# A change to a kernel

A Trainium2 kernel in Tile for eight cores. Each change is traced through the code before it is run; then its result is given, and at the end why.

## The inputs

From the reference program:

~~~python
D_MODEL = 1024
BATCH = 1
SEQ = 512
DEPTH = 2
N_MIXERS = 4
RMS_EPS = 1e-6
LN_EPS = 1e-5
SSD_EXPAND = 2
SSD_D_INNER = SSD_EXPAND * D_MODEL
SSD_HEAD_DIM = 64
SSD_N_HEADS = SSD_D_INNER // SSD_HEAD_DIM
SSD_N_GROUPS = 8
SSD_HEADS_PER_GROUP = SSD_N_HEADS // SSD_N_GROUPS
SSD_D_STATE = 128
SSD_CONV = 4
SSD_CHUNK = 128
SSD_BC_DIM = SSD_N_GROUPS * SSD_D_STATE
SSD_CONV_DIM = SSD_D_INNER + 2 * SSD_BC_DIM
SSD_IN_DIM = SSD_D_INNER + SSD_CONV_DIM + SSD_N_HEADS
CONF_WIDTH = D_MODEL
CONF_KERNEL = 31
LRU_WIDTH = 1280
LRU_BLOCK = 256
LRU_N_BLOCKS = LRU_WIDTH // LRU_BLOCK
LRU_CONV = 4
LRU_C = 8.0
SGU_CHUNK = 128
SGU_FFN = 4 * D_MODEL
SGU_HALF = SGU_FFN // 2
SGU_GROUPS = 8
SGU_GROUP_DIM = SGU_HALF // SGU_GROUPS
FFN_HIDDEN = 2816
FFN_CONV = 3
kernel_name = 'hybrid_interleaved_ssd_conformer_rglru_gmlp'
_first_inputs = setup_float32
_narrow_inputs = setup_float32
~~~

The reference program's inputs, by name, type and shape, before any split over the cores:

~~~text
x: bfloat16 [1, 512, 1024]
norm_mix: bfloat16 [2, 1024]
norm_ffn: bfloat16 [2, 1024]
norm_final: bfloat16 [1024]
a_in_proj: bfloat16 [1, 1024, 6176]
a_conv_w: bfloat16 [1, 4, 4096]
a_conv_b: bfloat16 [1, 4096]
a_dt_bias: bfloat16 [1, 32]
a_log: bfloat16 [1, 32]
a_d_skip: bfloat16 [1, 32]
a_norm: bfloat16 [1, 2048]
a_out_proj: bfloat16 [1, 2048, 1024]
b_pw1_w: bfloat16 [1, 1024, 2048]
b_pw1_b: bfloat16 [1, 2048]
b_dw_w: bfloat16 [1, 31, 1024]
b_dw_b: bfloat16 [1, 1024]
b_ln_g: bfloat16 [1, 1024]
b_ln_b: bfloat16 [1, 1024]
b_pw2_w: bfloat16 [1, 1024, 1024]
b_pw2_b: bfloat16 [1, 1024]
c_in_w: bfloat16 [0, 1024, 2560]
c_in_b: bfloat16 [0, 2560]
c_conv_w: bfloat16 [0, 4, 1280]
c_conv_b: bfloat16 [0, 1280]
c_ga_w: bfloat16 [0, 5, 256, 256]
c_ga_b: bfloat16 [0, 5, 256]
c_gx_w: bfloat16 [0, 5, 256, 256]
c_gx_b: bfloat16 [0, 5, 256]
c_lambda: bfloat16 [0, 1280]
c_out_w: bfloat16 [0, 1280, 1024]
c_out_b: bfloat16 [0, 1024]
d_in_w: bfloat16 [0, 1024, 4096]
d_in_b: bfloat16 [0, 4096]
d_ln_g: bfloat16 [0, 2048]
d_ln_b: bfloat16 [0, 2048]
d_sp_w: bfloat16 [0, 8, 128, 128]
d_sp_b: bfloat16 [0, 8, 128]
d_out_w: bfloat16 [0, 2048, 1024]
d_out_b: bfloat16 [0, 1024]
f_up_w: bfloat16 [2, 1024, 5632]
f_conv_w: bfloat16 [2, 3, 5632]
f_conv_b: bfloat16 [2, 5632]
f_down_w: bfloat16 [2, 2816, 1024]
~~~

## The kernel

This version passes the check below.

~~~python
from concourse import mybir
import concourse.bass as bass
A = mybir.AluOpType
F = mybir.ActivationFunctionType
MESH = ("core_a", "core_b", "hbm")
def input_shard_spec():
    return {
        "a_out_proj": (None, MESH, None),
        "f_down_w": (None, MESH, None),
        "a_dt_bias": (None, MESH),
        "a_log": (None, MESH),
        "a_d_skip": (None, MESH),
        "a_norm": (None, MESH),
        "b_dw_w": (None, None, MESH),
        "b_dw_b": (None, MESH),
    }
def kernel(tc, ins, outs):
    nc = tc.nc
    bf, f32 = mybir.dt.bfloat16, mybir.dt.float32
    V, S, G, T = nc.vector, nc.scalar, nc.gpsimd, nc.tensor
    ds = bass.ds
    out = outs[0]
    GRP = [list(range(8))]
    W = 256
    x = ins["x"][0]
    pid = nc.partition_id()
    with tc.sbuf_pool(name="wp", bufs=1) as wp, tc.sbuf_pool(name="tp", bufs=2) as tp, \
            tc.psum_pool(name="pm", bufs=7) as pm, tc.psum_pool(name="pk", bufs=1) as pk, tc.manual_schedule():
        def wt(name, shape, dt=bf, tag=None):
            return wp.tile(shape, dt, name=name, tag=tag or name)
        def mm_ps():
            return pm.tile([128, 512], f32, name="mm")
        def sm_ps():
            return pm.tile([128, 512], f32, name="mm")
        def tr_ps():
            return pm.tile([128, 1024], bf, name="mm")
        def bc(ap, shape):
            return ap.to_broadcast(shape)
        xall = wt("xall", [128, 4, 1024], tag="shA")
        xt = [xall[:, i, :] for i in range(4)]
        xo = wt("xo", [64, 1024])
        nm_nat = wt("nm_nat", [10, 128])
        gbc = wt("gbc", [128, 1024])
        cv_nat = wt("cv_nat", [5, 512])
        p_nat = wt("p_nat", [83, 128])
        f_nat = wt("f_nat", [16, 352])
        al = wt("al", [128, 4])
        dtb = wt("dtb", [128, 4])
        dk = wt("dk", [128, 4])
        w_x = wt("w_x", [128, 8, 256], tag="shB0")
        w_b = wt("w_b", [128, 8, 128])
        w_c = wt("w_c", [128, 8, 128])
        w_z = wt("w_z", [128, 8, 256], tag="shB1")
        w_dt = wt("w_dt", [128, 8, 4])
        w_o = wt("w_o", [128, 2, 1024])
        w_up = [[wt(f"w_up0{v}", [128, 8, 352]) for v in range(2)], None]
        w_dn = [wt("w_dn0", [128, 3, 1024]), None]
        w_p2 = wt("w_p2", [128, 8, 1024])
        ident = wt("ident", [128, 128])
        identf = wt("identf", [32, 32], f32)
        ones = wt("ones", [128, 512])
        onesf = wt("onesf", [32, 128], f32)
        oinv = wt("oinv", [128, 128])
        U = wt("U", [128, 128])
        mneg = wt("mneg", [128, 128])
        mhalf = wt("mhalf", [128, 4], f32)
        V.memset(ones[:], 1.0)
        G.affine_select(out=ident[:], in_=ones[:, 0:128], pattern=[[-1, 128]], compare_op=A.is_equal,
                        fill=0.0, base=0, channel_multiplier=1)
        V.memset(p_nat[:], 0.0)
        V.memset(onesf[:], 1.0)
        V.memset(mhalf[:], -0.5)
        G.affine_select(out=U[:], in_=ones[:, 0:128], pattern=[[1, 128]], compare_op=A.is_ge,
                        fill=0.0, base=0, channel_multiplier=-1)
        V.memset(oinv[:], 1.0 / 1024.0)
        Q = nc.sync
        ip = ins["a_in_proj"][0]
        cw, cb_ = ins["a_conv_w"][0], ins["a_conv_b"]
        def wload(q, dst, src, c0, n):
            return q.dma_start(out=dst, in_=src[:, ds(c0, n)].rearrange("(t p) c -> p t c", p=128))
        for i in range(4):
            Q.dma_start(out=xt[i], in_=x[128 * i:128 * i + 128, :])
        S.dma_start(out=gbc[:], in_=ins["norm_mix"][0].partition_broadcast(128))
        G.dma_start(out=dtb[:], in_=ins["a_dt_bias"][0].partition_broadcast(128))
        G.dma_start(out=al[:], in_=ins["a_log"][0].partition_broadcast(128))
        G.dma_start(out=cv_nat[0:4, 256:384], in_=cw[:, ds(pid * 128 + 2048, 128)])
        G.dma_start(out=cv_nat[0:4, 384:512], in_=cw[:, ds(pid * 128 + 3072, 128)])
        G.dma_start(out=cv_nat[0:4, 0:256], in_=cw[:, ds(pid * 256, 256)])
        wload(Q, w_dt[:], ip, pid * 4 + 6144, 4)
        wload(Q, w_b[:], ip, pid * 128 + 4096, 128)
        wload(Q, w_c[:], ip, pid * 128 + 5120, 128)
        Q.dma_start(out=cv_nat[4:5, 0:256], in_=cb_[:, ds(pid * 256, 256)])
        Q.dma_start(out=cv_nat[4:5, 256:384], in_=cb_[:, ds(pid * 128 + 2048, 128)])
        Q.dma_start(out=cv_nat[4:5, 384:512], in_=cb_[:, ds(pid * 128 + 3072, 128)])
        wload(Q, w_x[:], ip, pid * 256 + 2048, 256)
        wload(Q, w_z[:], ip, pid * 256, 256)
        Q.dma_start(out=dk[:], in_=ins["a_d_skip"][0].partition_broadcast(128))
        Q.dma_start(out=nm_nat[0:8, :], in_=ins["norm_mix"][1].rearrange("(t p) -> t p", p=128))
        Q.dma_start(out=nm_nat[8:10, :], in_=ins["a_norm"][0].rearrange("(r p) -> r p", p=128))
        Q.dma_start(out=w_o[:], in_=ins["a_out_proj"][0].rearrange("(t p) c -> p t c", p=128))
        for b in range(2):
            Q.dma_start(out=xo[32 * b:32 * b + 32, :], in_=x[ds(pid * 32 + 256 * b, 32), :])
        def fcol(l, v, k):
            return 6 * v + 3 * l + k if k < 3 else 12 + 2 * v + l
        def ffn_loads(l):
            fu, fd = ins["f_up_w"][l], ins["f_down_w"][l]
            for v in range(2):
                wload(Q, w_up[l][v][:], fu, pid * 352 + 2816 * v, 352)
            Q.dma_start(out=w_dn[l][:, 0:2, :], in_=fd[0:256, :].rearrange("(t p) c -> p t c", p=128))
            Q.dma_start(out=w_dn[l][0:96, 2, :], in_=fd[256:352, :])
        ffn_loads(0)
        for v in range(2):
            for l in range(2):
                Q.dma_start(out=f_nat[6 * v + 3 * l:6 * v + 3 * l + 3, :], in_=ins["f_conv_w"][l][:, ds(pid * 352 + 2816 * v, 352)])
            Q.dma_start(out=f_nat[12 + 2 * v:14 + 2 * v, :], in_=ins["f_conv_b"][:, ds(pid * 352 + 2816 * v, 352)])
        Q.dma_start(out=p_nat[0:16, :], in_=ins["norm_ffn"].rearrange("l (t p) -> (l t) p", p=128))
        Q.dma_start(out=p_nat[16:24, :], in_=ins["norm_final"].rearrange("(t p) -> t p", p=128))
        Q.dma_start(out=p_nat[24:32, :], in_=ins["b_pw2_b"][0].rearrange("(t p) -> t p", p=128))
        Q.dma_start(out=p_nat[32:40, :], in_=ins["b_ln_g"][0].rearrange("(t p) -> t p", p=128))
        Q.dma_start(out=p_nat[40:48, :], in_=ins["b_ln_b"][0].rearrange("(t p) -> t p", p=128))
        Q.dma_start(out=p_nat[48:50, :], in_=ins["b_pw1_b"][0].rearrange("(v c) -> v c", v=2)[:, ds(pid * 128, 128)])
        Q.dma_start(out=p_nat[50:81, :], in_=ins["b_dw_w"][0])
        Q.dma_start(out=p_nat[82:83, :], in_=ins["b_dw_b"][:, :])
        Q.dma_start(out=w_p2[:], in_=ins["b_pw2_w"][0].rearrange("(t p) c -> p t c", p=128))
        NE = 9
        ex = {}
        for b in range(2):
            ex["ys", b] = wt(f"r_ys{b}", [128, 8, 256])
            ex["sq", b] = wt(f"r_sq{b}", [128, 8, 32])
            ex["r1", b] = wt(f"r_r1{b}", [128, 8, 32], f32)
            ex["u1", b] = wt(f"r_u1{b}", [128, 8, 256])
            ex["f1", b] = wt(f"r_f1{b}", [128, 8, 256])
            ex["u2", b] = wt(f"r_u2{b}", [128, 8, 256])
            ex["cf", b] = wt(f"r_cf{b}", [128, 8, 32])
        bufs = list(ex.values())
        for b in range(2):
            ex["u3", b] = ex["u1", b]
            ex["f2", b] = ex["f1", b]
            ex["o", b] = ex["u2", b]
            ex["r3", b] = ex["r1", b]
        keys = list(ex)
        with tc.collective(replica_groups=GRP, shared_outs=[t_[:] for t_ in bufs], sems=len(keys)) as cc:
            sem = {k: cc.sems[i] for i, k in enumerate(keys)}
            def ag(key, src):
                n = cc.remote_dma_broadcast_einops(ex[key][:], src, remote_sem=sem[key], repeat="R p f -> S p R f")
                cc.wait_inc(sem[key], n, acquire=[ex[key][:]])
            def a2a(key, src):
                o = ex[key][:]
                n = cc.remote_dma_broadcast_einops(o, src, remote_sem=sem[key], rearrange="R p S f -> S p R f")
                cc.wait_inc(sem[key], n, acquire=[ex[key][:]])
            keep = pk.tile([128, 512], f32, name="keep")
            def warm(n):
                for _ in range(n):
                    T.matmul(keep[:], lhsT=ident[:], rhs=ones[:], start=True, stop=True)
            def run(main, *sides, every=1):
                sides = list(sides)
                for i, _ in enumerate(main):
                    if i % every == every - 1:
                        for sd_ in sides:
                            next(sd_, None)
                for sd_ in sides:
                    for _ in sd_:
                        pass
            def chain(*gens):
                for g_ in gens:
                    yield from g_
            def sums(p, lhs):
                for i, l_ in enumerate(lhs):
                    T.matmul(p[0:32, 0:1], lhsT=l_, rhs=ones[:, 0:1], start=(i == 0), stop=(i == len(lhs) - 1))
            def rstd_diag(p, scale, eps):
                v = tp.tile([32, 1], f32, name="rv")
                V.tensor_scalar(v[:], p[0:32, 0:1], scale, eps, A.mult, A.add)
                r = tp.tile([32, 1], f32, name="rr")
                G.tensor_tensor(r[:], v[:], mhalf[0:32, 0:1], A.pow)
                d_ = tp.tile([32, 32], f32, name="rd")
                V.tensor_scalar(d_[:], identf[:], r[:], None, A.mult)
                return d_
            def spread(p, d_):
                T.matmul(p[:, 32:64], lhsT=onesf[:], rhs=d_[:], start=True, stop=True)
                return p[:, 32:64]
            def k8(t_):
                return t_.rearrange("p (k e) -> p k e", k=8)
            def norm_steps(b, gcol, finish):
                sq = tp.tile([128, 8, 32], bf, name="nsq")
                S.activation(sq[:], h[b][:], F.Square)
                hg = tp.tile([128, 8, 32], f32, name="hg")
                G.tensor_tensor(hg[:], h[b][:], bc(gcol.unsqueeze(2), [128, 8, 32]), A.mult)
                yield
                p = sm_ps()
                sums(p, [sq[:, k, :] for k in range(8)])
                d_ = rstd_diag(p, 1.0 / 1024.0, 1e-6)
                yield
                r = spread(p, d_)
                u = tp.tile([128, 8, 32], bf, name="nu")
                V.tensor_tensor(u[:], hg[:], bc(r.unsqueeze(1), [128, 8, 32]), A.mult)
                finish(u)
                yield
            def send_u(key):
                def f(u):
                    ag(key, u[:].rearrange("p k e -> p (k e)"))
                return f
            def norm_late_steps(b, gcol, ukey, rkey):
                u = tp.tile([128, 8, 32], bf, name="nu")
                V.tensor_tensor(u[:], h[b][:], bc(gcol.unsqueeze(2), [128, 8, 32]), A.mult)
                ag((ukey, b), u[:].rearrange("p k e -> p (k e)"))
                sq = tp.tile([128, 8, 32], bf, name="nsq")
                S.activation(sq[:], h[b][:], F.Square)
                yield
                p = sm_ps()
                sums(p, [sq[:, k, :] for k in range(8)])
                d_ = rstd_diag(p, 1.0 / 1024.0, 1e-6)
                yield
                r = spread(p, d_)
                rs = tp.tile([128, 32], f32, name="nrs")
                V.tensor_copy(rs[:], r)
                ag((rkey, b), rs[:])
                yield
            def reduce8(key, n):
                p = sm_ps()
                rc = ex[key]
                for r in range(8):
                    T.matmul(p[:, 0:n], lhsT=ident[:], rhs=rc[:, r, :], start=(r == 0), stop=(r == 7))
                return p
            def uview(key):
                return ex[key][:].rearrange("p r (k e) -> p r k e", k=8)
            def resid_steps(key, b, gcol, finish):
                p = reduce8((key, b), 256)
                V.tensor_tensor(h[b][:], k8(p[:, 0:256]), h[b][:], A.add)
                yield from norm_steps(b, gcol, finish)
            rsy = {}
            def ssd_rstd_steps(b):
                q = sm_ps()
                sums(q, [ex["sq", b][:, i, :] for i in range(8)])
                d_ = rstd_diag(q, 1.0 / 2048.0, 1e-6)
                yield
                r = spread(q, d_)
                rsy[b] = tp.tile([128, 32], f32, name="rsy")
                V.tensor_copy(rsy[b][:], r)
                yield
            def ssd_resid_steps(b):
                p = reduce8(("ys", b), 256)
                yt2 = tp.tile([128, 8, 32], f32, name="yt2")
                V.tensor_tensor(yt2[:], k8(p[:, 0:256]), bc(rsy[b][:].unsqueeze(1), [128, 8, 32]), A.mult)
                V.tensor_tensor(h[b][:], h[b][:], yt2[:], A.add)
                yield from norm_late_steps(b, g_ffn[0], "u1", "r1")
            S.preload_act_table_set("natural_log_exp_and_others")
            u0all = wt("u0all", [128, 2, 8, 256], tag="shC")
            u0 = [u0all[:, b] for b in range(2)]
            ss0 = [wt(f"ss0{b}", [128, 2], f32) for b in range(2)]
            r0 = [wt(f"r0{b}", [128, 2], f32) for b in range(2)]
            junk = wt("junk", [128, 1024], tag="snd0")
            junkv = wt("junkv", [128, 1024], tag="snd1")
            S.activation(junk[:], xt[0], F.Square, accum_out=ss0[0][:, 0:1])
            V.scalar_tensor_tensor(junkv[:], xt[1], 1.0, xt[1], A.mult, A.mult, accum_out=ss0[0][:, 1:2])
            S.activation(junk[:], xt[2], F.Square, accum_out=ss0[1][:, 0:1])
            S.activation(junk[:], xt[3], F.Square, accum_out=ss0[1][:, 1:2])
            def rstd0(b):
                v0 = tp.tile([128, 2], f32, name="v0")
                V.tensor_scalar(v0[:], ss0[b][:], 1.0 / 1024.0, 1e-6, A.mult, A.add)
                G.tensor_tensor(r0[b][:], v0[:], mhalf[:, 0:2], A.pow)
            def scale_g(i):
                V.tensor_tensor(xt[i], xt[i], gbc[:], A.mult)
            def xpose(i):
                b = i // 2
                xg = wt(f"xg{i}", [128, 1024], tag=f"fdg{i % 2}")
                V.tensor_scalar(xg[:], xt[i], r0[b][:, i % 2:i % 2 + 1], None, A.mult)
                t2_ = [tr_ps(), tr_ps()]
                for k in range(8):
                    T.transpose(t2_[k // 4][:, 128 * (k % 4):128 * (k % 4) + 128], xg[:, 128 * k:128 * k + 128], ident[:])
                o = u0[b][:, :, 128 * (i % 2):128 * (i % 2) + 128]
                S.activation(o[:, 0:4, :], t2_[0][:, 0:512].rearrange("p (k s) -> p k s", k=4), F.Copy)
                V.tensor_copy(o[:, 4:8, :], t2_[1][:, 0:512].rearrange("p (k s) -> p k s", k=4))
            pdt = sm_ps()
            def dt_mm(c):
                b = c // 2
                for k in range(8):
                    T.matmul(pdt[:, 4 * c:4 * c + 4], lhsT=u0[b][:, k, 128 * (c % 2):128 * (c % 2) + 128],
                             rhs=w_dt[:, k, :], start=(k == 0), stop=(k == 7))
            rstd0(0)
            scale_g(0)
            scale_g(1)
            V.tensor_copy(identf[:], ident[0:32, 0:32])
            V.tensor_scalar(mneg[:], U[:], 30000.0, -30000.0, A.mult, A.add)
            warm(13)
            xpose(0)
            warm(2)
            xpose(1)
            rstd0(1)
            scale_g(2)
            scale_g(3)
            rawt = wt("rawt", [128, 4, 3 + 512])
            G.memset(rawt[:, :, 0:3], 0.0)
            wsel = [lambda k: w_x[:, k, 0:128], lambda k: w_x[:, k, 128:256], lambda k: w_b[:, k, :], lambda k: w_c[:, k, :]]
            def in_pair(b, i0):
                p = mm_ps()
                for e in range(2):
                    for k in range(8):
                        T.matmul(p[:, W * e:W * e + W], lhsT=wsel[i0 + e](k), rhs=u0[b][:, k, :], start=(k == 0), stop=(k == 7))
                V.tensor_copy(rawt[:, i0:i0 + 2, 3 + W * b:3 + W * b + W], p[:].rearrange("p (e t) -> p e t", e=2))
            cvp = wt("cvp", [128, 4, 5], f32)
            dg = wt("dg", [128, 16, 128])
            Dc = wt("Dc", [128, 2], f32)
            gn = wt("gn", [128, 10], f32)
            def conv_params():
                t1 = tr_ps()
                for i in range(4):
                    T.transpose(t1[:, 8 * i:8 * i + 5], cv_nat[:, 128 * i:128 * i + 128], ident[0:5, 0:5])
                V.tensor_copy(cvp[:], t1[:, 0:32].rearrange("p (i k) -> p i k", i=4)[:, :, 0:5])
                for i in (2, 3, 0, 1):
                    G.tensor_tensor(dg[:, 4 * i:4 * i + 4, :], bc(ident[:].unsqueeze(1), [128, 4, 128]),
                                    bc(cvp[:, i, 0:4].unsqueeze(2), [128, 4, 128]), A.mult)
            dt_mm(0)
            dt_mm(1)
            warm(3)
            xpose(2)
            warm(2)
            xpose(3)
            dt_mm(2)
            dt_mm(3)
            conv_params()
            ea = wt("ea", [128, 4], f32)
            S.activation(ea[:], al[:], F.Exp)
            dv = wt("dv", [128, 4, 4], f32)
            V.tensor_tensor(dv[:], pdt[:, 0:16].rearrange("p (c j) -> p c j", c=4),
                            bc(dtb[:].unsqueeze(1), [128, 4, 4]), A.add)
            dn = wt("dn", [128, 4, 4], f32)
            V.scalar_tensor_tensor(dn[:], dv[:], -1.0, dv[:], A.mult, A.min)
            de = wt("de", [128, 4, 4], f32)
            S.activation(de[:], dn[:], F.Exp)
            dl = wt("dl", [128, 4, 4], f32)
            S.activation(dl[:], de[:], F.Ln, bias=1.0)
            dts = wt("dts", [128, 4, 4], f32)
            V.scalar_tensor_tensor(dts[:], dv[:], 0.0, dl[:], A.max, A.add)
            dA = wt("dA", [128, 4, 4], f32)
            V.scalar_tensor_tensor(dA[:], dts[:], -1.0, bc(ea[:].unsqueeze(1), [128, 4, 4]), A.mult, A.mult)
            dh = wt("dh", [128, 16])
            V.tensor_copy(dh[:], dA[:].rearrange("p c j -> p (c j)"))
            in_pair(0, 2)
            nacs = wt("nacs", [128, 16], f32)
            Eall = wt("Eall", [128, 4, 4, 128], tag="shD")
            Ee = [Eall[:, c] for c in range(4)]
            Ll = [wt(f"Ll{c}", [128, 4, 128]) for c in range(4)]
            def decay(c):
                R = mm_ps()
                for j in range(4):
                    q = 4 * c + j
                    T.matmul(R[:, 128 * j:128 * j + 128], lhsT=bc(dh[:, q:q + 1], [128, 128]), rhs=U[:], start=True, stop=True)
                Rv = R[:].rearrange("p (j t) -> p j t", j=4)
                Rm = tp.tile([128, 4, 128], f32, name="Rm")
                for j in range(4):
                    V.scalar_tensor_tensor(Rm[:, j, :], Rv[:, j, :], nacs[:, 4 * c + j:4 * c + j + 1], mneg[:], A.add, A.add)
                if c > 0:
                    S.activation(Ee[c], Rv, F.Exp)
                S.activation(Ll[c][:], Rm[:], F.Exp)
            pac = sm_ps()
            T.matmul(pac[:, 0:16], lhsT=U[:], rhs=dh[:], start=True, stop=True)
            V.tensor_scalar(nacs[:], pac[:, 0:16], -1.0, None, A.mult)
            decay(0)
            decay(1)
            in_pair(0, 0)
            decay(2)
            decay(3)
            V.tensor_copy(Dc[0:64, :], dk[0:64, 0:4:2])
            V.tensor_copy(Dc[64:128, :], dk[64:128, 1:4:2])
            in_pair(1, 2)
            in_pair(1, 0)
            act = [[wt(f"xbc{i}{b}", [128, W]) for b in range(2)] for i in range(4)]
            zs = [wt(f"zs{b}", [128, 2, W]) for b in range(2)]
            def conv_pair(b, i0):
                p = mm_ps()
                for e in range(2):
                    i = i0 + e
                    for k in range(4):
                        T.matmul(p[:, W * e:W * e + W], lhsT=dg[:, 4 * i + k, :], rhs=rawt[:, i, W * b + k:W * b + k + W], start=(k == 0), stop=(k == 3))
                for e in range(2):
                    i = i0 + e
                    S.activation(act[i][b][:], p[:, W * e:W * e + W], F.Silu, bias=cvp[:, i, 4:5])
            def z_pair(b):
                p = mm_ps()
                for i in range(2):
                    for k in range(8):
                        T.matmul(p[:, W * i:W * i + W], lhsT=w_z[:, k, 128 * i:128 * i + 128], rhs=u0[b][:, k, :], start=(k == 0), stop=(k == 7))
                S.activation(zs[b][:], p[:].rearrange("p (e t) -> p e t", e=2), F.Silu)
            conv_pair(0, 2)
            conv_pair(0, 0)
            t0 = tr_ps()
            T.transpose(t0[:, 0:10], nm_nat[:], ident[0:10, 0:10])
            V.tensor_copy(gn[:], t0[:, 0:10])
            for t in range(2):
                V.tensor_scalar(w_o[:, t, :], w_o[:, t, :], gn[:, 8 + t:9 + t], None, A.mult)
            St = wt("St", [128, 4, 64], f32)
            state = {}
            def core_a(c):
                b, cs = c // 2, slice(128 * (c % 2), 128 * (c % 2) + 128)
                BT, CT = act[2][b][:, cs], act[3][b][:, cs]
                pcb = sm_ps()
                T.matmul(pcb[:, 0:128], lhsT=BT, rhs=CT, start=True, stop=True)
                ptx = tr_ps()
                if c < 3:
                    T.transpose(ptx[:, 256:384], BT, ident[:])
                T.transpose(ptx[:, 0:128], act[0][b][:, cs], ident[:])
                T.transpose(ptx[:, 128:256], act[1][b][:, cs], ident[:])
                cbm = tp.tile([128, 128], bf, name="cbm")
                S.activation(cbm[:], pcb[:, 0:128], F.Copy)
                M = tp.tile([128, 4, 128], bf, name="M")
                V.tensor_tensor(M[:], Ll[c][:], bc(cbm[:].unsqueeze(1), [128, 4, 128]), A.mult)
                xd = tp.tile([128, 4, 64], bf, name="xd")
                V.tensor_tensor(xd[:], ptx[:, 0:256].rearrange("p (j e) -> p j e", j=4),
                                bc(dts[:, c, :].unsqueeze(2), [128, 4, 64]), A.mult)
                CE = Bn = xw = None
                if c < 3:
                    Bn = tp.tile([128, 128], bf, name="Bn")
                    S.activation(Bn[:], ptx[:, 256:384], F.Copy)
                    xw = tp.tile([128, 4, 64], bf, name="xw")
                    V.tensor_tensor(xw[:], xd[:], bc(Ll[c][:, :, 127:128], [128, 4, 64]), A.mult)
                if c > 0:
                    CE = tp.tile([128, 4, 128], bf, name="CE")
                    V.tensor_tensor(CE[:], Ee[c], bc(CT.unsqueeze(1), [128, 4, 128]), A.mult)
                state[c] = (M, xd, CE, Bn, xw)
            def core_s(c):
                M, xd, CE, Bn, xw = state[c]
                pst = sm_ps()
                T.matmul(pst[:, 0:256], lhsT=Bn[:], rhs=xw[:].rearrange("p j e -> p (j e)"), start=True, stop=True)
                psv = pst[:, 0:256].rearrange("p (j e) -> p j e", j=4)
                Sb = tp.tile([128, 4, 64], bf, name="Sb")
                if c == 0:
                    V.tensor_copy(Sb[:], psv)
                    V.tensor_copy(St[:], psv)
                else:
                    sd_ = tp.tile([128, 4, 64], f32, name="sd")
                    V.tensor_tensor(sd_[:], St[:], bc(Ee[c][:, :, 127:128], [128, 4, 64]), A.mult)
                    V.tensor_tensor(Sb[:], sd_[:], psv, A.add)
                    if c < 2:
                        V.tensor_tensor(St[:], sd_[:], psv, A.add)
                state["S", c + 1] = Sb
            def core_y(c, pyv):
                cs = slice(128 * (c % 2), 128 * (c % 2) + 128)
                M, xd, CE, Bn, xw = state[c]
                for j in range(4):
                    o = pyv[64 * (j % 2):64 * (j % 2) + 64, j // 2, cs]
                    T.matmul(o, lhsT=xd[:, j, :], rhs=M[:, j, :], start=True, stop=(c == 0))
                    if c > 0:
                        T.matmul(o, lhsT=state["S", c][:, j, :], rhs=CE[:, j, :], start=False, stop=True)
            def y_out(b, pyv):
                snd = wt(f"s_ys{b}", [128, 8, 8, 32], tag=f"snd{b}")
                yg, sq = [], []
                for i in range(2):
                    yd = tp.tile([128, W], bf, name="yd")
                    V.scalar_tensor_tensor(yd[:], act[i][b][:], Dc[:, i:i + 1], pyv[:, i, :], A.mult, A.add)
                    g_ = tp.tile([128, W], bf, name=f"yg{i}")
                    V.tensor_tensor(g_[:], yd[:], zs[b][:, i, :], A.mult)
                    q_ = tp.tile([128, W], bf, name=f"ysq{i}")
                    S.activation(q_[:], g_[:], F.Square)
                    yg.append(g_)
                    sq.append(q_)
                sqs = tp.tile([128, W], bf, name="sqs")
                V.tensor_tensor(sqs[:], sq[0][:], sq[1][:], A.add)
                a2a(("sq", b), sqs[:].rearrange("p (s e) -> p s e", s=8))
                yield
                for d2 in range(4):
                    p = mm_ps()
                    for e in range(2):
                        d = 2 * d2 + e
                        for t in range(2):
                            T.matmul(p[:, W * e:W * e + W], lhsT=w_o[:, t, 128 * d:128 * d + 128], rhs=yg[t][:], start=(t == 0), stop=(t == 1))
                    o = snd[:, :, 2 * d2:2 * d2 + 2, :].rearrange("p s d e -> p d s e")
                    i_ = p[:].rearrange("p (d s e) -> p d s e", d=2, s=8)
                    if d2 % 2 == 0:
                        S.activation(o, i_, F.Copy)
                    else:
                        V.tensor_copy(o, i_)
                    if d2 == 3:
                        a2a(("ys", b), snd[:].rearrange("p s d e -> p s (d e)"))
                    yield
            core_a(0)
            core_a(1)
            z_pair(0)
            py0 = mm_ps()
            pyv0 = py0[:].rearrange("p (a t) -> p a t", a=2)
            core_s(0)
            core_y(0, pyv0)
            conv_pair(1, 2)
            core_y(1, pyv0)
            core_s(1)
            yo = y_out(0, pyv0)
            next(yo)
            conv_pair(1, 0)
            core_a(2)
            for _ in yo:
                pass
            core_a(3)
            yr = ssd_rstd_steps(0)
            next(yr)
            z_pair(1)
            pc = wt("pc", [128, 83], f32)
            t2 = tr_ps()
            T.transpose(t2[:, 0:83], p_nat[:], ident[0:83, 0:83])
            V.tensor_copy(pc[:], t2[:, 0:83])
            fc = wt("fc", [128, 3, 16], f32)
            t3 = tr_ps()
            for m in range(3):
                mp = 128 if m < 2 else 96
                T.transpose(t3[0:mp, 16 * m:16 * m + 16], f_nat[:, 128 * m:128 * m + mp], ident[0:16, 0:16])
            V.tensor_copy(fc[:, 0:2, :], t3[:, 0:32].rearrange("p (m k) -> p m k", m=2))
            V.tensor_copy(fc[0:96, 2, :], t3[0:96, 32:48])
            g_ffn = [pc[:, 0:8], pc[:, 8:16]]
            g_fin, p2b, lng, lnb = pc[:, 16:24], pc[:, 24:32], pc[:, 32:40], pc[:, 40:48]
            h = [wt(f"h{b}", [128, 8, 32], f32) for b in range(2)]
            t4 = tr_ps()
            for k in range(8):
                T.transpose(t4[:, 64 * k:64 * k + 64], xo[:, 128 * k:128 * k + 128], ident[0:64, 0:64])
            for b in range(2):
                V.tensor_copy(h[b][:], t4[:, 0:512].rearrange("p (k s) -> p k s", k=8)[:, :, 32 * b:32 * b + 32])
            next(yr)
            py1 = mm_ps()
            pyv1 = py1[:].rearrange("p (a t) -> p a t", a=2)
            core_s(2)
            core_y(2, pyv1)
            rs0 = ssd_resid_steps(0)
            next(rs0)
            core_y(3, pyv1)
            fdg = [wt(f"fdgd{l}", [128, 3, 3, 128], tag=f"fdg{l}") for l in range(2)]
            def make_fdg(l):
                for m in range(3):
                    mp = 128 if m < 2 else 96
                    V.tensor_tensor(fdg[l][0:mp, m], bc(ident[0:mp, :].unsqueeze(1), [mp, 3, 128]),
                                    bc(fc[0:mp, m, fcol(l, 0, 0):fcol(l, 0, 0) + 3].unsqueeze(2), [mp, 3, 128]), A.mult)
            yo = y_out(1, pyv1)
            next(yo)
            next(rs0)
            next(yo)
            next(yo)
            make_fdg(0)
            for _ in rs0:
                pass
            for _ in yo:
                pass
            w_p1 = wt("w_p1", [128, 2, 8, 128], tag="shD")
            w_p1a, w_p1g = w_p1[:, 0], w_p1[:, 1]
            p1 = ins["b_pw1_w"][0]
            wload(nc.sync, w_p1a, p1, pid * 128, 128)
            wload(nc.sync, w_p1g, p1, pid * 128 + 1024, 128)
            w_up[1] = [wt(f"w_up1{v}", [128, 8, 352], tag=f"shB{v}") for v in range(2)]
            w_dn[1] = wt("w_dn1", [128, 3, 1024], tag="shA")
            ffn_loads(1)
            frs = {}
            def ffn_steps(l, ukey, rkey, fkey, b):
                if b == 0:
                    frs[l] = [wt(f"fr{l}{m}", [128, 2, 2 + 512], tag=f"fr{m}") for m in range(3)]
                    for m in range(3):
                        G.memset(frs[l][m][:, :, 0:2], 0.0)
                fr = frs[l]
                uv = uview((ukey, b))
                rr_ = ex[rkey, b][:]
                res = [None] * 3
                val = [None] * 3
                def col(m, v, k):
                    mp = 128 if m < 2 else 96
                    return fc[0:mp, m, fcol(l, v, k):fcol(l, v, k) + 1]
                def scaled(m, vs, p):
                    mp = 128 if m < 2 else 96
                    n = len(vs)
                    V.tensor_tensor(fr[m][0:mp, vs[0]:vs[0] + n, 2 + W * b:2 + W * b + W].rearrange("p v (r e) -> p v r e", r=8),
                                    p[0:mp, 0:n * W].rearrange("p (v r e) -> p v r e", v=n, r=8),
                                    bc(rr_[0:mp].unsqueeze(1), [mp, n, 8, 32]), A.mult)
                def value(m):
                    mp = 128 if m < 2 else 96
                    rr = fr[m][0:mp, 1, :]
                    a0 = tp.tile([128, W], bf, name="fa0")
                    V.tensor_scalar(a0[0:mp, :], rr[:, 2 + W * b:2 + W * b + W], col(m, 1, 2), col(m, 1, 3), A.mult, A.add)
                    a1 = tp.tile([128, W], bf, name="fa1")
                    V.scalar_tensor_tensor(a1[0:mp, :], rr[:, 1 + W * b:1 + W * b + W], col(m, 1, 1), a0[0:mp, :], A.mult, A.add)
                    a2 = tp.tile([128, W], bf, name="fa2")
                    V.scalar_tensor_tensor(a2[0:mp, :], rr[:, W * b:W * b + W], col(m, 1, 0), a1[0:mp, :], A.mult, A.add)
                    val[m] = a2
                def up(m):
                    mp = 128 if m < 2 else 96
                    p = mm_ps()
                    for i, v in enumerate((0, 1) if m < 2 else (1, 0)):
                        if i == 1 and m > 0:
                            gate(m - 1)
                        if m == 2 and i == 1:
                            p = mm_ps()
                        o = W * v if m < 2 else 0
                        po = p[0:mp, o:o + W].rearrange("p (r e) -> p r e", r=8)
                        for k in range(8):
                            T.matmul(po, lhsT=w_up[l][v][:, k, 128 * m:128 * m + mp], rhs=uv[:, :, k, :], start=(k == 0), stop=(k == 7))
                        yield
                        if m == 2:
                            scaled(m, [v], p)
                            if v == 1:
                                value(m)
                    if m < 2:
                        scaled(m, [0, 1], p)
                        value(m)
                def gate(m):
                    mp = 128 if m < 2 else 96
                    pq = mm_ps()
                    for k in range(3):
                        T.matmul(pq[0:mp, 0:W], lhsT=fdg[l][0:mp, m, k, 0:mp], rhs=fr[m][0:mp, 0, W * b + k:W * b + k + W], start=(k == 0), stop=(k == 2))
                    sg = tp.tile([128, W], bf, name="fsg")
                    S.activation(sg[0:mp, :], pq[0:mp, 0:W], F.Silu, bias=col(m, 0, 3))
                    av = tp.tile([128, W], bf, name=f"fav{m}")
                    V.tensor_tensor(av[0:mp, :], sg[0:mp, :], val[m][0:mp, :], A.mult)
                    res[m] = av
                yield from up(0)
                yield from up(1)
                yield from up(2)
                snd = wt(f"s_{fkey}{b}", [128, 8, 8, 32], tag=f"snd{b}")
                pd = [mm_ps() for _ in range(4)]
                def down(d2, ms):
                    for e in range(2):
                        d = 2 * d2 + e
                        for m in ms:
                            mp = 128 if m < 2 else 96
                            T.matmul(pd[d2][:, W * e:W * e + W], lhsT=w_dn[l][0:mp, m, 128 * d:128 * d + 128], rhs=res[m][0:mp, :],
                                     start=(m == 0 and e == 0), stop=(m == 2 and e == 1))
                for d2 in range(4):
                    down(d2, (0,))
                gate(2)
                yield
                for d2 in range(4):
                    down(d2, (1,))
                yield
                for d2 in range(4):
                    down(d2, (2,))
                    o = snd[:, :, 2 * d2:2 * d2 + 2, :].rearrange("p s d e -> p d s e")
                    i_ = pd[d2][:].rearrange("p (d s e) -> p d s e", d=2, s=8)
                    if d2 % 2 == 0:
                        S.activation(o, i_, F.Copy)
                    else:
                        V.tensor_copy(o, i_)
                a2a((fkey, b), snd[:].rearrange("p s d e -> p s (d e)"))
                yield
            dwd = wt("dwd", [128, 4, 8, 32])
            dwp = wt("dwp", [128, 4, 8])
            id4 = wt("id4", [128, 32])
            gx = [wt(f"gx{g}", [128, 30 + 512], tag=f"gx{g}") for g in range(4)]
            def dwd_steps():
                yield
                make_fdg(1)
                yield
                for g in range(4):
                    G.memset(gx[g][:], 0.0)
                    for sh in range(4):
                        G.tensor_copy(dwp[32 * sh:32 * sh + 32, g, :], pc[32 * g:32 * g + 32, 50 + sh:50 + sh + 29:4])
                V.tensor_tensor(id4[:], ident[:, 0:32], ident[:, 32:64], A.add)
                V.tensor_tensor(id4[:], id4[:], ident[:, 64:96], A.add)
                V.tensor_tensor(id4[:], id4[:], ident[:, 96:128], A.add)
                yield
                V.tensor_tensor(dwd[:].rearrange("p g q c -> p (g q) c"), bc(id4[:].unsqueeze(1), [128, 32, 32]),
                                bc(dwp[:].rearrange("p g q -> p (g q)").unsqueeze(2), [128, 32, 32]), A.mult)
                yield
            def u2_send(b):
                def f(u):
                    send_u(("u2", b))(u)
                    G.tensor_tensor(h[b][:], h[b][:], bc(p2b.unsqueeze(2), [128, 8, 32]), A.add)
                return f
            warm(9)
            run(ffn_steps(0, "u1", "r1", "f1", 0), chain(ssd_rstd_steps(1), ssd_resid_steps(1)), dwd_steps())
            run(ffn_steps(0, "u1", "r1", "f1", 1), chain(iter([None] * 2), resid_steps("f1", 0, gn[:, 0:8], u2_send(0))))
            hb = wt("hb", [128, 1], f32)
            V.tensor_scalar(hb[:], pc[:, 49:50], 0.5, None, A.mult)
            def conf_steps(b):
                uv = uview(("u2", b))
                for v, w_ in ((0, w_p1g), (1, w_p1a)):
                    p = mm_ps()
                    po = p[:, 0:W].rearrange("p (r e) -> p r e", r=8)
                    for k in range(8):
                        T.matmul(po, lhsT=w_[:, k, :], rhs=uv[:, :, k, :], start=(k == 0), stop=(k == 7))
                    if v == 0:
                        th = tp.tile([128, W], bf, name="th")
                        S.activation(th[:], p[:, 0:W], F.Tanh, bias=hb[:], scale=0.5)
                        sg = tp.tile([128, W], bf, name="csg")
                        V.tensor_scalar(sg[:], th[:], 0.5, 0.5, A.mult, A.add)
                    else:
                        gl = tp.tile([128, W], bf, name="gl")
                        V.scalar_tensor_tensor(gl[:], p[:, 0:W], pc[:, 48:49], sg[:], A.add, A.mult)
                    yield
                n_ = 0
                for g in range(4):
                    for sh in range(4):
                        o = gx[g][32 * sh:32 * sh + 32, 30 + W * b - sh:30 + W * b - sh + W]
                        if n_ % 3 == 2:
                            S.activation(o, gl[32 * g:32 * g + 32, :], F.Copy)
                        else:
                            V.tensor_copy(o, gl[32 * g:32 * g + 32, :])
                        n_ += 1
                yield
                q = mm_ps()
                for k in range(8):
                    for g in range(4):
                        T.matmul(q[32 * g:32 * g + 32, 0:W], lhsT=dwd[:, g, k, :], rhs=gx[g][:, W * b + 4 * k:W * b + 4 * k + W], start=(k == 0), stop=(k == 7))
                yield
                cs_ = wt(f"s_cf{b}", [128, 8, 32])
                S.activation(cs_[:].rearrange("p s e -> p (s e)"), q[:, 0:W], F.Identity, bias=pc[:, 82:83])
                a2a(("cf", b), cs_[:])
                yield
            def ln_steps(b):
                rc = ex["cf", b]
                pmn = sm_ps()
                for k in range(8):
                    T.matmul(pmn[:, 0:32], lhsT=oinv[:], rhs=rc[:, k, :], start=(k == 0), stop=(k == 7))
                xc = tp.tile([128, 8, 32], f32, name="xc")
                V.scalar_tensor_tensor(xc[:], bc(pmn[:, 0:32].unsqueeze(1), [128, 8, 32]), -1.0, rc[:], A.mult, A.add)
                sq = tp.tile([128, 8, 32], bf, name="nsq")
                S.activation(sq[:], xc[:], F.Square)
                xg = tp.tile([128, 8, 32], f32, name="hg")
                G.tensor_tensor(xg[:], xc[:], bc(lng.unsqueeze(2), [128, 8, 32]), A.mult)
                yield
                q = sm_ps()
                sums(q, [sq[:, k, :] for k in range(8)])
                d_ = rstd_diag(q, 1.0 / 1024.0, 1e-5)
                yield
                r = spread(q, d_)
                xr = tp.tile([128, 8, 32], f32, name="yt2")
                V.tensor_tensor(xr[:], xg[:], bc(r.unsqueeze(1), [128, 8, 32]), A.mult)
                xb = tp.tile([128, 8, 32], f32, name="yt2")
                V.tensor_tensor(xb[:], xr[:], bc(lnb.unsqueeze(2), [128, 8, 32]), A.add)
                si = tp.tile([128, 8, 32], bf, name="si")
                S.activation(si[:], xb[:], F.Silu)
                yield
                p = mm_ps()
                for d in range(8):
                    for k in range(8):
                        T.matmul(p[:, 32 * d:32 * d + 32], lhsT=w_p2[:, k, 128 * d:128 * d + 128], rhs=si[:, k, :], start=(k == 0), stop=(k == 7))
                V.tensor_tensor(h[b][:], k8(p[:, 0:256]), h[b][:], A.add)
                yield from norm_late_steps(b, g_ffn[1], "u3", "r3")
            run(conf_steps(0), chain(iter([None]), resid_steps("f1", 1, gn[:, 0:8], u2_send(1))))
            run(conf_steps(1), chain(iter([None]), ln_steps(0)))
            warm(9)
            run(ffn_steps(1, "u3", "r3", "f2", 0), ln_steps(1))
            def final_steps(b):
                p = reduce8(("f2", b), 256)
                V.tensor_tensor(h[b][:], k8(p[:, 0:256]), h[b][:], A.add)
                sq = tp.tile([128, 8, 32], bf, name="nsq")
                S.activation(sq[:], h[b][:], F.Square)
                u = tp.tile([128, 8, 32], bf, name="nu")
                V.tensor_tensor(u[:], h[b][:], bc(g_fin.unsqueeze(2), [128, 8, 32]), A.mult)
                yield
                q = sm_ps()
                sums(q, [sq[:, k, :] for k in range(8)])
                v = tp.tile([128, 1], f32, name="fv")
                for i in range(4):
                    V.tensor_scalar(v[32 * i:32 * i + 32, :], q[0:32, 0:1], 1.0 / 1024.0, 1e-6, A.mult, A.add)
                r = tp.tile([128, 1], f32, name="frs")
                G.tensor_tensor(r[:], v[:], mhalf[:, 0:1], A.pow)
                pt_ = tr_ps()
                for k in range(8):
                    T.transpose(pt_[32 * (k // 2):32 * (k // 2) + 32, 128 * (k % 2):128 * (k % 2) + 128], u[:, k, :], ident[:])
                yield
                so = wt(f"s_o{b}", [128, 256])
                V.tensor_scalar(so[:], pt_[:, 0:256], r[:], None, A.mult)
                ag(("o", b), so[:])
                yield
            run(ffn_steps(1, "u3", "r3", "f2", 1), chain(iter([None] * 2), final_steps(0)))
            warm(9)
            for _ in final_steps(1):
                pass
        for b in range(2):
            for q in range(4):
                (nc.sync if q % 2 == 0 else S).dma_start(
                    out=out[0][256 * b:256 * b + 256, 256 * q:256 * q + 256].rearrange("(r s) e -> s r e", r=8),
                    in_=ex["o", b][32 * q:32 * q + 32, :, :])
~~~

## The check

Each version is built for the chip and then run in the instruction-level simulator with its race detector on. The run must end, and the outputs must be finite and agree with the reference within bounds. A version can fail by a data race, a semaphore race, a deadlock, NaN or inf, wrong values, a read of memory that it has not written, or a refusal by the build. The simulator fills memory that was never written with NaN and refuses most reads of bytes that still belong to an earlier tile. Tile gives a tile its slot at its first write; tiles of one tag take their slots in the order in which the code first writes them, while other ready work may be reordered; a deadlock over slots is found when the kernel is built. The race detector takes semaphore waits and drains, with what follows from them, as order. Queue order serves between TensorE's matmuls and transposes, except in the row-tile case below; on another engine it does not order a compute instruction's write after an earlier compute instruction's read, whatever the distance. It also counts as data races, when nothing orders them, two engines on one PSUM bank and 32-partition quadrant, reads included; two matmuls from different row tiles of one tiling mode into one bank and quadrant; and two Pool instructions in which different Q7 cores both read or both write the same 16 partitions, the cores being counted from each operand's start partition. A wait on an engine's compute instruction covers its earlier compute instructions. Most reads of SBUF or PSUM bytes last written under another tensor's name are refused, padding included.

## Change 1, to the kernel above

~~~diff
--- before.py
+++ after.py
@@ -108,7 +108,6 @@
                 wload(Q, w_up[l][v][:], fu, pid * 352 + 2816 * v, 352)
             Q.dma_start(out=w_dn[l][:, 0:2, :], in_=fd[0:256, :].rearrange("(t p) c -> p t c", p=128))
             Q.dma_start(out=w_dn[l][0:96, 2, :], in_=fd[256:352, :])
-        ffn_loads(0)
         for v in range(2):
             for l in range(2):
                 Q.dma_start(out=f_nat[6 * v + 3 * l:6 * v + 3 * l + 3, :], in_=ins["f_conv_w"][l][:, ds(pid * 352 + 2816 * v, 352)])
@@ -121,6 +120,7 @@
         Q.dma_start(out=p_nat[48:50, :], in_=ins["b_pw1_b"][0].rearrange("(v c) -> v c", v=2)[:, ds(pid * 128, 128)])
         Q.dma_start(out=p_nat[50:81, :], in_=ins["b_dw_w"][0])
         Q.dma_start(out=p_nat[82:83, :], in_=ins["b_dw_b"][:, :])
+        ffn_loads(0)
         Q.dma_start(out=w_p2[:], in_=ins["b_pw2_w"][0].rearrange("(t p) c -> p t c", p=128))
         NE = 9
         ex = {}
@@ -364,6 +364,32 @@
             V.tensor_copy(Dc[64:128, :], dk[64:128, 1:4:2])
             in_pair(1, 2)
             in_pair(1, 0)
+            pc = wt("pc", [128, 83], f32)
+            t2 = tr_ps()
+            T.transpose(t2[:, 0:83], p_nat[:], ident[0:83, 0:83])
+            V.tensor_copy(pc[:], t2[:, 0:83])
+            fc = wt("fc", [128, 3, 16], f32)
+            t3 = tr_ps()
+            for m in range(3):
+                mp = 128 if m < 2 else 96
+                T.transpose(t3[0:mp, 16 * m:16 * m + 16], f_nat[:, 128 * m:128 * m + mp], ident[0:16, 0:16])
+            V.tensor_copy(fc[:, 0:2, :], t3[:, 0:32].rearrange("p (m k) -> p m k", m=2))
+            V.tensor_copy(fc[0:96, 2, :], t3[0:96, 32:48])
+            g_ffn = [pc[:, 0:8], pc[:, 8:16]]
+            g_fin, p2b, lng, lnb = pc[:, 16:24], pc[:, 24:32], pc[:, 32:40], pc[:, 40:48]
+            h = [wt(f"h{b}", [128, 8, 32], f32) for b in range(2)]
+            t4 = tr_ps()
+            for k in range(8):
+                T.transpose(t4[:, 64 * k:64 * k + 64], xo[:, 128 * k:128 * k + 128], ident[0:64, 0:64])
+            for b in range(2):
+                V.tensor_copy(h[b][:], t4[:, 0:512].rearrange("p (k s) -> p k s", k=8)[:, :, 32 * b:32 * b + 32])
+            fdg = [wt(f"fdgd{l}", [128, 4, 3, 128], tag=f"fdg{l}") for l in range(2)]
+            def make_fdg(l):
+                for i, (m, v) in enumerate(((0, 0), (1, 0), (2, 0), (2, 1))):
+                    mp = 128 if m < 2 else 96
+                    V.tensor_tensor(fdg[l][0:mp, i], bc(ident[0:mp, :].unsqueeze(1), [mp, 3, 128]),
+                                    bc(fc[0:mp, m, fcol(l, v, 0):fcol(l, v, 0) + 3].unsqueeze(2), [mp, 3, 128]), A.mult)
+            make_fdg(0)
             act = [[wt(f"xbc{i}{b}", [128, W]) for b in range(2)] for i in range(4)]
             zs = [wt(f"zs{b}", [128, 2, W]) for b in range(2)]
             def conv_pair(b, i0):
@@ -449,7 +475,7 @@
                     V.scalar_tensor_tensor(yd[:], act[i][b][:], Dc[:, i:i + 1], pyv[:, i, :], A.mult, A.add)
                     g_ = tp.tile([128, W], bf, name=f"yg{i}")
                     V.tensor_tensor(g_[:], yd[:], zs[b][:, i, :], A.mult)
-                    q_ = tp.tile([128, W], bf, name=f"ysq{i}")
+                    q_ = tp.tile([128, W], bf, name="ysq")
                     S.activation(q_[:], g_[:], F.Square)
                     yg.append(g_)
                     sq.append(q_)
@@ -485,54 +511,28 @@
             yo = y_out(0, pyv0)
             next(yo)
             conv_pair(1, 0)
-            core_a(2)
             for _ in yo:
                 pass
+            core_a(2)
             core_a(3)
             yr = ssd_rstd_steps(0)
             next(yr)
             z_pair(1)
-            pc = wt("pc", [128, 83], f32)
-            t2 = tr_ps()
-            T.transpose(t2[:, 0:83], p_nat[:], ident[0:83, 0:83])
-            V.tensor_copy(pc[:], t2[:, 0:83])
-            fc = wt("fc", [128, 3, 16], f32)
-            t3 = tr_ps()
-            for m in range(3):
-                mp = 128 if m < 2 else 96
-                T.transpose(t3[0:mp, 16 * m:16 * m + 16], f_nat[:, 128 * m:128 * m + mp], ident[0:16, 0:16])
-            V.tensor_copy(fc[:, 0:2, :], t3[:, 0:32].rearrange("p (m k) -> p m k", m=2))
-            V.tensor_copy(fc[0:96, 2, :], t3[0:96, 32:48])
-            g_ffn = [pc[:, 0:8], pc[:, 8:16]]
-            g_fin, p2b, lng, lnb = pc[:, 16:24], pc[:, 24:32], pc[:, 32:40], pc[:, 40:48]
-            h = [wt(f"h{b}", [128, 8, 32], f32) for b in range(2)]
-            t4 = tr_ps()
-            for k in range(8):
-                T.transpose(t4[:, 64 * k:64 * k + 64], xo[:, 128 * k:128 * k + 128], ident[0:64, 0:64])
-            for b in range(2):
-                V.tensor_copy(h[b][:], t4[:, 0:512].rearrange("p (k s) -> p k s", k=8)[:, :, 32 * b:32 * b + 32])
             next(yr)
             py1 = mm_ps()
             pyv1 = py1[:].rearrange("p (a t) -> p a t", a=2)
             core_s(2)
             core_y(2, pyv1)
+            core_y(3, pyv1)
+            yo = y_out(1, pyv1)
+            next(yo)
             rs0 = ssd_resid_steps(0)
             next(rs0)
-            core_y(3, pyv1)
-            fdg = [wt(f"fdgd{l}", [128, 3, 3, 128], tag=f"fdg{l}") for l in range(2)]
-            def make_fdg(l):
-                for m in range(3):
-                    mp = 128 if m < 2 else 96
-                    V.tensor_tensor(fdg[l][0:mp, m], bc(ident[0:mp, :].unsqueeze(1), [mp, 3, 128]),
-                                    bc(fc[0:mp, m, fcol(l, 0, 0):fcol(l, 0, 0) + 3].unsqueeze(2), [mp, 3, 128]), A.mult)
-            yo = y_out(1, pyv1)
+            next(yo)
             next(yo)
             next(rs0)
             next(yo)
-            next(yo)
-            make_fdg(0)
-            for _ in rs0:
-                pass
+            next(rs0)
             for _ in yo:
                 pass
             w_p1 = wt("w_p1", [128, 2, 8, 128], tag="shD")
@@ -588,20 +588,26 @@
                         yield
                         if m == 2:
                             scaled(m, [v], p)
-                            if v == 1:
-                                value(m)
                     if m < 2:
                         scaled(m, [0, 1], p)
                         value(m)
-                def gate(m):
+                def tap(m, v):
                     mp = 128 if m < 2 else 96
                     pq = mm_ps()
                     for k in range(3):
-                        T.matmul(pq[0:mp, 0:W], lhsT=fdg[l][0:mp, m, k, 0:mp], rhs=fr[m][0:mp, 0, W * b + k:W * b + k + W], start=(k == 0), stop=(k == 2))
+                        T.matmul(pq[0:mp, 0:W], lhsT=fdg[l][0:mp, m + v, k, 0:mp], rhs=fr[m][0:mp, v, W * b + k:W * b + k + W], start=(k == 0), stop=(k == 2))
+                    return pq
+                def gate(m):
+                    mp = 128 if m < 2 else 96
+                    vq = tap(m, 1) if m == 2 else None
+                    pq = tap(m, 0)
                     sg = tp.tile([128, W], bf, name="fsg")
                     S.activation(sg[0:mp, :], pq[0:mp, 0:W], F.Silu, bias=col(m, 0, 3))
                     av = tp.tile([128, W], bf, name=f"fav{m}")
-                    V.tensor_tensor(av[0:mp, :], sg[0:mp, :], val[m][0:mp, :], A.mult)
+                    if m == 2:
+                        V.scalar_tensor_tensor(av[0:mp, :], vq[0:mp, 0:W], col(m, 1, 3), sg[0:mp, :], A.add, A.mult)
+                    else:
+                        V.tensor_tensor(av[0:mp, :], sg[0:mp, :], val[m][0:mp, :], A.mult)
                     res[m] = av
                 yield from up(0)
                 yield from up(1)
@@ -636,14 +642,16 @@
             dwp = wt("dwp", [128, 4, 8])
             id4 = wt("id4", [128, 32])
             gx = [wt(f"gx{g}", [128, 30 + 512], tag=f"gx{g}") for g in range(4)]
+            for g in range(4):
+                G.memset(gx[g][:], 0.0)
             def dwd_steps():
                 yield
                 make_fdg(1)
                 yield
                 for g in range(4):
-                    G.memset(gx[g][:], 0.0)
                     for sh in range(4):
-                        G.tensor_copy(dwp[32 * sh:32 * sh + 32, g, :], pc[32 * g:32 * g + 32, 50 + sh:50 + sh + 29:4])
+                        S.activation(dwp[32 * sh:32 * sh + 32, g, :], pc[32 * g:32 * g + 32, 50 + sh:50 + sh + 29:4], F.Copy)
+                    yield
                 V.tensor_tensor(id4[:], ident[:, 0:32], ident[:, 32:64], A.add)
                 V.tensor_tensor(id4[:], id4[:], ident[:, 64:96], A.add)
                 V.tensor_tensor(id4[:], id4[:], ident[:, 96:128], A.add)
@@ -691,7 +699,6 @@
                 for k in range(8):
                     for g in range(4):
                         T.matmul(q[32 * g:32 * g + 32, 0:W], lhsT=dwd[:, g, k, :], rhs=gx[g][:, W * b + 4 * k:W * b + 4 * k + W], start=(k == 0), stop=(k == 7))
-                yield
                 cs_ = wt(f"s_cf{b}", [128, 8, 32])
                 S.activation(cs_[:].rearrange("p s e -> p (s e)"), q[:, 0:W], F.Identity, bias=pc[:, 82:83])
                 a2a(("cf", b), cs_[:])
@@ -726,8 +733,11 @@
                         T.matmul(p[:, 32 * d:32 * d + 32], lhsT=w_p2[:, k, 128 * d:128 * d + 128], rhs=si[:, k, :], start=(k == 0), stop=(k == 7))
                 V.tensor_tensor(h[b][:], k8(p[:, 0:256]), h[b][:], A.add)
                 yield from norm_late_steps(b, g_ffn[1], "u3", "r3")
-            run(conf_steps(0), chain(iter([None]), resid_steps("f1", 1, gn[:, 0:8], u2_send(1))))
-            run(conf_steps(1), chain(iter([None]), ln_steps(0)))
+            c0, c1 = conf_steps(0), conf_steps(1)
+            q1 = resid_steps("f1", 1, gn[:, 0:8], u2_send(1))
+            l0 = ln_steps(0)
+            for g_ in (c0, c0, q1, c0, q1, c0, q1, l0, l0, l0, c1, c1, c1, l0, l0, c1, l0):
+                next(g_)
             warm(9)
             run(ffn_steps(1, "u3", "r3", "f2", 0), ln_steps(1))
             def final_steps(b):
~~~

### Trace

1. The hunks in order.
   - `ffn_loads(0)` moves behind the `p_nat` loads on `nc.sync`.
   - `pc`, `fc`, `h`, `fdg` and `make_fdg(0)` move ahead of the conv code. `fdgd` grows to `[128, 4, 3, 128]`, tags `fdg0` and `fdg1`.
   - `ysq0`/`ysq1` become one tag `ysq` with two slots.
   - `core_a(2)` moves after the drain of `yo`; `core_y(3)` and `y_out(1)` now precede the first `next(rs0)`.
   - `value(2)` is replaced by PE taps through `tap(2, 1)`, index `m + v`, one more PSUM tile `vq`.
   - The `gx` memsets leave `dwd_steps`; the `dwp` copies go from Pool to ScalarE, with a yield per `g`.
   - `conf_steps` loses a yield; two `run` calls become a hand-written list of 17 `next` calls.

2. DMA move. The `w_up[0]` and `w_dn[0]` tiles have tags of their own and are first read in `ffn_steps(0, ...)`. The loads need no earlier result, so the new order on the queue withholds nothing. `w_up[1]` and `w_dn[1]` are still loaded by the later `ffn_loads(1)`.

3. Does the moved block read only written data? `pc` comes from `p_nat`: `V.memset(p_nat[:], 0.0)` covers row 81, and DMAs fill rows 0-80 and 82. `f_nat` rows: 6v+3l+0..2 gives 0-11, and 12-13 and 14-15 hold biases, so all 16 are written. `h` comes from `xo`, both halves loaded. `fcol` is defined above. The transpose of 83 bf16 elements zeroes the half-word behind column 82, which the copy `t2[:, 0:83]` does not take. Closed.

4. The `fdg` slots. Tag `fdg0` carries `xg0`, `xg2`, `fdgd0`; tag `fdg1` carries `xg1`, `xg3`, `fdgd1`. The transposes that read `xg2` and `xg3` are issued before `make_fdg(0)`, so no release lies behind its waiter. Entries: i=0 is (0,0), 1 is (1,0), 2 is (2,0), 3 is (2,1). `tap(2,0)` takes index 2 and `tap(2,1)` index 3; `tap(0,0)` and `tap(1,0)` take 0 and 1. Rows 96-127 of entries 2 and 3 are unwritten, but `lhsT=fdg[l][0:mp, m + v, k, 0:mp]` stops at 96. No foreign byte is read.

5. Space, bytes per partition with 32-byte padding.
   - `wp` through `mhalf`: 70656, counting shared tags at their maximum (`xall` 8192, `shB` 5632 twice).
   - The exchange buffers: 2 × 18432 = 36864, giving 107520. `u0all` 8192, the small statistics 128 and `snd` 8192 give 124032.
   - `fdg` at 2 × 3072 gives 130176; `rawt` 4128, then `cvp`, `dg`, `Dc`, `gn` 4288, give 138592. The dt tiles 448, `nacs` 64, `shD` 4096 and `Ll` 4096 give 147296.
   - `act`, `zs`, `St`: 6656. `pc`, `fc`, `h`: 2592. `fr`: 6240. `dwd`, `dwp`, `id4`: 2176. `gx`: 4352. The rest: 2080. Sum 171392.
   - `tp`: 20000 per slot set, 40000 for two.
   
   The total is 211392. The Trainium skill's SBUF page leaves about 208 KiB after the descriptor scratch. The change adds 1536 and saves 1024 through `ysq`, net 512, with about 1,400 left. This fits, narrowly.

6. `ysq` with two slots. In `y_out(0)` both tiles live until `sqs` reads them; exactly two are needed. `y_out(1)`'s first one waits for the `sqs` of `y_out(0)`, issued far earlier. No cycle.

7. Reordered SSD core. `core_a(2)` needs `act[..][1]`, produced by both `conv_pair(1, ...)` calls above it. `core_y(3)` needs `state["S", 3]`, made in `core_s(2)` just above. `M` slot reuse in `core_a(2)` and `core_a(3)` waits on `core_y(0)` and `core_y(1)`, already issued. `yo` of b=1 yields five times: `next` runs first, then twice, then once, and the loop takes the last and sends `ys`. `rs0` gets three `next` calls: reduce with the `u1` send, sums, spread with the `r1` send; nothing remains after that yield. `rsy[0]` is set by the second `next(yr)` before them.

8. `tap(2, 1)` arithmetic. `fr` column 2+t holds x[t], so `W * b + k` pairs tap k with x[t-2+k], as `value` did. The weights are `fcol(l,1,0..2)`, and the bias `col(m, 1, 3)` is added before the multiply by `sg`. For b=1 columns 256-257 come from b=0's write; for b=0 columns 0-1 come from the memset of both v. `scaled(2, [1], p)` and `scaled(2, [0], p)` precede `gate(2)`. The VectorE instruction has one PSUM tensor, `vq`, and one SBUF tensor, `sg`, both from partition 0. Values agree up to bf16 rounding.

9. Can the extra PSUM tile lock up the seven `mm` slots? `gate(2)` runs with four `pd` tiles open; `vq` and `pq` make six. Side tiles: in the first FFN run the chain's last spread falls after the fifth main yield; in the second likewise; with `ln_steps(1)` after the sixth; with `final_steps(0)` its last step is after the fifth. Six main yields precede `gate(2)`, so no side holds a bank then, and none takes one before the `pd` evacuation. Even strict rotation leaves `pd[0]` unclaimed until its evacuation is issued. Closed by the counts.

10. `dwd_steps`. For sh=3 the slice is 53:82:4, columns 53 to 81, eight elements, within 83. Source and output partitions start at multiples of 32 on ScalarE with one input; both are SBUF. All 16 pieces write `dwp` before the product. Nine main yields: y0 empty, y1 `make_fdg(1)`, y2-y5 the copies, y6 `id4`, y7 `dwd`. The `gx` memsets precede every `conf_steps` copy, with Tile's dependency between them.

11. The list of `next` calls. `c0` and `c1` appear 4 times each and `conf_steps` yields 2+1+1 = 4. `q1` appears 3 times, `resid_steps` yields 3. `l0` appears 3+2+1 = 6 times; `ln_steps` yields 3 plus the three of `norm_late_steps`. No StopIteration and nothing left unsent. `c1` starts after `q1` sent `u2` for b=1, `l0` after `c0` sent `cf`. At most one PSUM tile is held between these calls besides the current one.

12. Reused exchange buffers: does `u3` for b=0 overwrite `u1` on a peer that still reads it? The send follows receipt of `cf` from all cores; each sent `cf` after `u2`, which follows the `f1` exchange, and `f1` follows its last `u1` and `r1` reads, including the `scaled(2, ...)` pair through `tap` and `av`. `o` over `u2` follows `f2`, sent after both conformer halves. Each key keeps its own semaphore. The order of sends is the same on every core.

13. No fault was found. The riskiest new access is the `vq` read in `gate(2)` with its seventh-bank pressure, closed by the six-tile count of step 9; second is the SBUF margin of about 1.4 KiB. The forecast is a pass.

Verdict before the run: it passes the check (chance of passing: 86 in 100).

### Result

The version passed the check.

## Why change 1 passed

A near version read memory that it had not written, or went out of bounds:

~~~text
concourse.bass_interp.WorkerFailure: Worker process crashed during simulation: 1 (exit code 1), 2 (exit code 1), 3 (exit code 1), 4 (exit code 1), 5 (exit code 1), 6 (exit code 1), 7 (exit code 1), 8 (exit code 1)
Worker 1 raised RuntimeError: Attempt to read data for sbuf tensor r_cf0_199 (id: 40) accessed memory that's uninitialized
(The other workers' errors are in this exception's `raised`, and on stderr.)
~~~

From that version to this one:

~~~diff
--- before.py
+++ after.py
@@ -476,5 +476,5 @@
                     g_ = tp.tile([128, W], bf, name=f"yg{i}")
                     V.tensor_tensor(g_[:], yd[:], zs[b][:, i, :], A.mult)
-                    q_ = tp.tile([128, W], bf, name=f"ysq{i}")
+                    q_ = tp.tile([128, W], bf, name="ysq")
                     S.activation(q_[:], g_[:], F.Square)
                     yg.append(g_)
@@ -700,5 +700,4 @@
                     for g in range(4):
                         T.matmul(q[32 * g:32 * g + 32, 0:W], lhsT=dwd[:, g, k, :], rhs=gx[g][:, W * b + 4 * k:W * b + 4 * k + W], start=(k == 0), stop=(k == 7))
-                yield
                 cs_ = wt(f"s_cf{b}", [128, 8, 32])
                 S.activation(cs_[:].rearrange("p s e -> p (s e)"), q[:, 0:W], F.Identity, bias=pc[:, 82:83])
~~~

The version holds because the hand-written list `(c0, c0, q1, c0, q1, c0, q1, l0, l0, l0, c1, c1, c1, l0, l0, c1, l0)` calls each generator exactly as often as it yields. `conf_steps` yields twice in the `v, w_` loop, once after the `gx` copies and once after `a2a(("cf", b), cs_[:])`: four yields, and `c0` stands in the list four times. The fourth call therefore runs the depthwise matmuls, writes `cs_` and traces the send, before the first `l0` reads `rc = ex["cf", b]`.

In the near version a further `yield` stood between those matmuls and `cs_`. The fourth `next(c0)` stopped there. Nothing resumes `c0`, so the b=0 send and its `cc.wait_inc` were never traced. The first `l0` then reads `rc[:, k, :]` of the `r_cf0` buffer, which has no writer. The message names that tensor: `sbuf tensor r_cf0_199 ... accessed memory that's uninitialized`.

The deciding rule comes from the code: a generator stopped at a yield emits nothing past it. The announcement would also have been what makes readers of `ex["cf", 0]` wait for the count. In the kernel before the change, `run` exhausted its main generator with a `for`, so an extra yield there cost nothing.

On a chip. No chip run of this version is shown, and a pass in the simulator leaves that open.

The trace in hindsight. The forecast was right. Step 11 decided it: "`conf_steps` yields 2+1+1 = 4" against four `c0` entries is the count the near version broke. Recounted, `q1` 3, `l0` 6, `c1` 4 and the total of 17 also agree.

Step 13 misnames the risk: "seventh-bank pressure" should be six tiles, four `pd` plus `vq` and `pq`, as step 9 counts. It also ranks the `vq` read and the space margin as the riskiest places, while the near version broke at the call list.

Step 5's sum recounts to 211392 bytes, about 1,400 below the limit of about 208 KiB. The build settles that the kernel fits and that the PSUM slots form no cycle.

To carry over. When a loop that exhausts a generator is replaced by a fixed list of `next` calls, count the yields against the list and check that the step holding the send is reached before the buffer's first reader.
